# Flat layout of the split-weight buffers, with a column offset for the V slabs and the second down-projection slabs

A Trainium2 kernel in raw Bass, reviewed for correctness before it was run.

## The reference

~~~python
import math
import jax, jax.numpy as jnp
from jax import lax
import numpy as np
D_MODEL = 1024
BATCH = 1
SEQ = 512
DEPTH = 1
CHUNK = 64
MIX_WIDTH = D_MODEL
LRU_WIDTH = MIX_WIDTH // 2
ATT_WIDTH = MIX_WIDTH - LRU_WIDTH
LRU_BLOCKS = 8
LRU_BLOCK_W = LRU_WIDTH // LRU_BLOCKS
CONV_W = 4
LRU_C = 8.0
ATT_HEADS = 8
ATT_HEAD_DIM = ATT_WIDTH // ATT_HEADS
Q_BLOCK = 128
D_FF = -(-8 * D_MODEL // (3 * 256)) * 256
IN_COLS = 2 * LRU_WIDTH + 3 * ATT_WIDTH
EPS = 1e-6
def rms_norm(x, g):
    xf = x.astype(jnp.float32)
    xf = xf * lax.rsqrt(jnp.mean(xf * xf, axis=-1, keepdims=True) + EPS)
    return xf.astype(x.dtype) * g
def causal_depthwise_conv(x, w, b):
    s = x.shape[1]
    xp = jnp.pad(x, ((0, 0), (CONV_W - 1, 0), (0, 0)))
    y = b
    for i in range(CONV_W):
        y = y + xp[:, i:i + s, :] * w[i]
    return y
def block_diag_linear(x, w, b):
    bsz, s, _ = x.shape
    xb = x.reshape(bsz, s, LRU_BLOCKS, LRU_BLOCK_W)
    y = jnp.einsum('bsnc,ncd->bsnd', xb, w) + b
    return y.reshape(bsz, s, LRU_WIDTH)
def rg_lru(x, w_rg, b_rg, w_ig, b_ig, lam):
    r = jax.nn.sigmoid(block_diag_linear(x, w_rg, b_rg).astype(jnp.float32))
    i = jax.nn.sigmoid(block_diag_linear(x, w_ig, b_ig).astype(jnp.float32))
    log_a = -LRU_C * r * jax.nn.softplus(-lam.astype(jnp.float32))
    a = jnp.exp(log_a)
    mult = jnp.sqrt(-jnp.expm1(2.0 * log_a))
    bterm = mult * (i * x.astype(jnp.float32))
    def combine(e1, e2):
        a1, b1 = e1
        a2, b2 = e2
        return a1 * a2, a2 * b1 + b2
    _, h = lax.associative_scan(combine, (a, bterm), axis=1)
    return h.astype(x.dtype)
def stick_breaking_attention(q, k, v):
    bsz, s, h, dh = q.shape
    nb = s // Q_BLOCK
    scale = 1.0 / math.sqrt(dh)
    qb = q.reshape(bsz, nb, Q_BLOCK, h, dh).transpose(1, 0, 2, 3, 4)
    key_pos = jnp.arange(s)
    def one_block(args):
        q_blk, blk = args
        z = jnp.einsum('bqhd,bkhd->bhqk', q_blk, k).astype(jnp.float32) * scale
        t = blk * Q_BLOCK + jnp.arange(Q_BLOCK)
        mask = key_pos[None, :] < t[:, None]
        log_beta = jax.nn.log_sigmoid(z)
        log_1mb = jnp.where(mask, jax.nn.log_sigmoid(-z), 0.0)
        suffix = lax.cumsum(log_1mb, axis=3, reverse=True) - log_1mb
        att = jnp.where(mask, jnp.exp(log_beta + suffix), 0.0)
        return jnp.einsum('bhqk,bkhd->bqhd', att.astype(v.dtype), v)
    out = lax.map(one_block, (qb, jnp.arange(nb)))
    return out.transpose(1, 0, 2, 3, 4).reshape(bsz, s, h, dh)
def first_inputs(seed: int = 0) -> dict:
    key = jax.random.key(seed)
    ks = jax.random.split(key, 20)
    f32 = jnp.float32
    nrm = lambda k, shp, sc: jax.random.normal(k, shp, f32) * sc
    gain = lambda k, shp: 1.0 + 0.05 * jax.random.normal(k, shp, f32)
    x = jax.random.normal(ks[0], (BATCH, SEQ, D_MODEL), f32)
    u = jax.random.uniform(ks[9], (DEPTH, LRU_WIDTH), f32, 0.9, 0.999)
    a0 = u ** (1.0 / LRU_C)
    lru_lambda = jnp.log(a0) - jnp.log1p(-a0)
    return {
        "x": x,
        "norm_mix": gain(ks[1], (DEPTH, D_MODEL)),
        "w_in": nrm(ks[2], (DEPTH, D_MODEL, IN_COLS), D_MODEL ** -0.5),
        "conv_w": nrm(ks[3], (DEPTH, CONV_W, LRU_WIDTH), CONV_W ** -0.5),
        "conv_b": nrm(ks[4], (DEPTH, LRU_WIDTH), 0.01),
        "w_rg": nrm(ks[5], (DEPTH, LRU_BLOCKS, LRU_BLOCK_W, LRU_BLOCK_W), LRU_BLOCK_W ** -0.5),
        "b_rg": nrm(ks[6], (DEPTH, LRU_BLOCKS, LRU_BLOCK_W), 0.01),
        "w_ig": nrm(ks[7], (DEPTH, LRU_BLOCKS, LRU_BLOCK_W, LRU_BLOCK_W), LRU_BLOCK_W ** -0.5),
        "b_ig": nrm(ks[8], (DEPTH, LRU_BLOCKS, LRU_BLOCK_W), 0.01),
        "lru_lambda": lru_lambda,
        "norm_lru_out": gain(ks[10], (DEPTH, LRU_WIDTH)),
        "norm_att_out": gain(ks[11], (DEPTH, ATT_WIDTH)),
        "w_out": nrm(ks[12], (DEPTH, MIX_WIDTH, D_MODEL), MIX_WIDTH ** -0.5),
        "norm_ffn": gain(ks[13], (DEPTH, D_MODEL)),
        "w_ffn_in": nrm(ks[14], (DEPTH, D_MODEL, 2 * D_FF), D_MODEL ** -0.5),
        "w_ffn_out": nrm(ks[15], (DEPTH, D_FF, D_MODEL), D_FF ** -0.5),
        "norm_final": gain(ks[16], (D_MODEL,)),
    }
def first_block(x, norm_mix, w_in, conv_w, conv_b, w_rg, b_rg, w_ig, b_ig, lru_lambda,
              norm_lru_out, norm_att_out, w_out, norm_ffn, w_ffn_in, w_ffn_out, norm_final):
    bsz, s, _ = x.shape
    for l in range(DEPTH):
        h = rms_norm(x, norm_mix[l])
        u = jnp.einsum('bsd,de->bse', h, w_in[l])
        o = 0
        lru_x = u[..., o:o + LRU_WIDTH]; o += LRU_WIDTH
        lru_g = u[..., o:o + LRU_WIDTH]; o += LRU_WIDTH
        q = u[..., o:o + ATT_WIDTH].reshape(bsz, s, ATT_HEADS, ATT_HEAD_DIM); o += ATT_WIDTH
        k = u[..., o:o + ATT_WIDTH].reshape(bsz, s, ATT_HEADS, ATT_HEAD_DIM); o += ATT_WIDTH
        v = u[..., o:o + ATT_WIDTH].reshape(bsz, s, ATT_HEADS, ATT_HEAD_DIM)
        xc = causal_depthwise_conv(lru_x, conv_w[l], conv_b[l])
        hl = rg_lru(xc, w_rg[l], b_rg[l], w_ig[l], b_ig[l], lru_lambda[l])
        y_lru = jax.nn.gelu(lru_g) * hl
        y_att = stick_breaking_attention(q, k, v).reshape(bsz, s, ATT_WIDTH)
        y = jnp.concatenate([rms_norm(y_lru, norm_lru_out[l]),
                             rms_norm(y_att, norm_att_out[l])], axis=-1)
        x = x + jnp.einsum('bse,ed->bsd', y, w_out[l])
        h2 = rms_norm(x, norm_ffn[l])
        gu = jnp.einsum('bsd,df->bsf', h2, w_ffn_in[l])
        x = x + jnp.einsum('bsf,fd->bsd', jax.nn.silu(gu[..., :D_FF]) * gu[..., D_FF:], w_ffn_out[l])
    return rms_norm(x, norm_final)
CONV_WIDTH = D_MODEL // 2
CONV_GROUPS = 8
CONV_K = 3
ATTN_HEADS = 8
HEAD_DIM = 64
ATTN_WIDTH = ATTN_HEADS * HEAD_DIM
N_BRANCH = 2
FFN_HIDDEN = 2816
FFN_CONV_K = 3
IN_SPLITS = (CONV_WIDTH, CONV_WIDTH, CONV_WIDTH, ATTN_WIDTH, ATTN_WIDTH, ATTN_WIDTH, ATTN_HEADS, N_BRANCH * D_MODEL)
IN_WIDTH = sum(IN_SPLITS)
def rms_norm_2(x, g):
    x32 = x.astype(jnp.float32)
    y = x32 * lax.rsqrt(jnp.mean(x32 * x32, axis=-1, keepdims=True) + EPS)
    return y.astype(x.dtype) * g
def causal_dwconv(x, w):
    K = w.shape[0]
    S = x.shape[1]
    xp = jnp.pad(x, ((0, 0), (K - 1, 0), (0, 0)))
    y = xp[:, K - 1:K - 1 + S, :] * w[K - 1]
    for k in range(K - 1):
        y = y + xp[:, k:k + S, :] * w[k]
    return y
def forgetting_attention(q, k, v, log_f):
    B, S, H, hd = q.shape
    scale = 1.0 / np.sqrt(hd).astype(np.float32)
    F = jnp.cumsum(log_f, axis=1).transpose(0, 2, 1)
    qh = q.transpose(0, 2, 1, 3).astype(jnp.float32) * scale
    kh = k.transpose(0, 2, 1, 3).astype(jnp.float32)
    vh = v.transpose(0, 2, 1, 3).astype(jnp.float32)
    nb = S // Q_BLOCK
    q_blocks = qh.reshape(B, H, nb, Q_BLOCK, hd).transpose(2, 0, 1, 3, 4)
    fq_blocks = F.reshape(B, H, nb, Q_BLOCK).transpose(2, 0, 1, 3)
    k_pos = jnp.arange(S)
    def one_block(args):
        q_blk, fq_blk, i = args
        q_pos = i * Q_BLOCK + jnp.arange(Q_BLOCK)
        s = jnp.einsum('bhqd,bhkd->bhqk', q_blk, kh) + fq_blk[..., None] - F[:, :, None, :]
        s = jnp.where(k_pos[None, :] <= q_pos[:, None], s, -jnp.inf)
        p = jax.nn.softmax(s, axis=-1)
        return jnp.einsum('bhqk,bhkd->bhqd', p, vh)
    o = lax.map(one_block, (q_blocks, fq_blocks, jnp.arange(nb)))
    o = o.transpose(1, 0, 3, 2, 4).reshape(B, S, H * hd)
    return o.astype(q.dtype)
def second_inputs(seed: int = 0) -> dict:
    key = jax.random.key(seed)
    ks = jax.random.split(key, 16)
    f32 = jnp.float32
    L = DEPTH
    x = jax.random.normal(ks[0], (BATCH, SEQ, D_MODEL), f32)
    norm_mix_g = 1.0 + 0.02 * jax.random.normal(ks[1], (L, D_MODEL), f32)
    w_in = jax.random.normal(ks[2], (L, D_MODEL, IN_WIDTH), f32) * D_MODEL ** -0.5
    b_f = 2.0 + 0.5 * jax.random.normal(ks[3], (L, ATTN_HEADS), f32)
    b_gate = 0.02 * jax.random.normal(ks[4], (L, N_BRANCH * D_MODEL), f32)
    conv_mix_w = jax.random.normal(ks[5], (L, CONV_K, CONV_WIDTH), f32) * CONV_K ** -0.5
    w_out_conv = jax.random.normal(ks[6], (L, CONV_WIDTH, D_MODEL), f32) * CONV_WIDTH ** -0.5
    w_out_attn = jax.random.normal(ks[7], (L, ATTN_WIDTH, D_MODEL), f32) * ATTN_WIDTH ** -0.5
    w_o = jax.random.normal(ks[8], (L, D_MODEL, D_MODEL), f32) * D_MODEL ** -0.5
    norm_ffn_g = 1.0 + 0.02 * jax.random.normal(ks[9], (L, D_MODEL), f32)
    w_up = jax.random.normal(ks[10], (L, D_MODEL, 2 * FFN_HIDDEN), f32) * D_MODEL ** -0.5
    conv_ffn_w = jax.random.normal(ks[11], (L, FFN_CONV_K, 2 * FFN_HIDDEN), f32) * FFN_CONV_K ** -0.5
    w_down = jax.random.normal(ks[12], (L, FFN_HIDDEN, D_MODEL), f32) * FFN_HIDDEN ** -0.5
    norm_f_g = 1.0 + 0.02 * jax.random.normal(ks[13], (D_MODEL,), f32)
    return {"x": x, "norm_mix_g": norm_mix_g, "w_in": w_in, "b_f": b_f, "b_gate": b_gate,
            "conv_mix_w": conv_mix_w, "w_out_conv": w_out_conv, "w_out_attn": w_out_attn,
            "w_o": w_o, "norm_ffn_g": norm_ffn_g, "w_up": w_up, "conv_ffn_w": conv_ffn_w,
            "w_down": w_down, "norm_f_g": norm_f_g}
def second_block(x, norm_mix_g, w_in, b_f, b_gate, conv_mix_w, w_out_conv, w_out_attn,
              w_o, norm_ffn_g, w_up, conv_ffn_w, w_down, norm_f_g):
    B, S, _ = x.shape
    split_idx = list(np.cumsum(IN_SPLITS)[:-1])
    for l in range(DEPTH):
        h = rms_norm_2(x, norm_mix_g[l])
        proj = h @ w_in[l]
        cb, cc, cin, q, k, v, f_logit, g_logit = jnp.split(proj, split_idx, axis=-1)
        u = causal_dwconv(cc * cin, conv_mix_w[l])
        y_conv = (cb * u) @ w_out_conv[l]
        log_f = jax.nn.log_sigmoid((f_logit + b_f[l]).astype(jnp.float32))
        o = forgetting_attention(q.reshape(B, S, ATTN_HEADS, HEAD_DIM),
                                 k.reshape(B, S, ATTN_HEADS, HEAD_DIM),
                                 v.reshape(B, S, ATTN_HEADS, HEAD_DIM), log_f)
        y_attn = o @ w_out_attn[l]
        gates = jax.nn.sigmoid(g_logit + b_gate[l])
        g_conv, g_attn = jnp.split(gates, 2, axis=-1)
        x = x + (g_conv * y_conv + g_attn * y_attn) @ w_o[l]
        h = rms_norm_2(x, norm_ffn_g[l])
        up = causal_dwconv(h @ w_up[l], conv_ffn_w[l])
        a, b = jnp.split(up, 2, axis=-1)
        x = x + (jax.nn.silu(a) * b) @ w_down[l]
    return rms_norm_2(x, norm_f_g)
def setup_inputs(seed=0):
    out = dict(first_inputs(seed))
    for name, value in second_inputs(seed + 1).items():
        if name != "x":
            out[name + "_2"] = value
    return out
def reference(
    x, norm_mix, w_in, conv_w, conv_b, w_rg, b_rg, w_ig, b_ig, lru_lambda, norm_lru_out,
    norm_att_out, w_out, norm_ffn, w_ffn_in, w_ffn_out, norm_final, norm_mix_g_2, w_in_2, b_f_2,
    b_gate_2, conv_mix_w_2, w_out_conv_2, w_out_attn_2, w_o_2, norm_ffn_g_2, w_up_2,
    conv_ffn_w_2, w_down_2, norm_f_g_2,
):
    x = first_block(
        x, norm_mix, w_in, conv_w, conv_b, w_rg, b_rg, w_ig, b_ig, lru_lambda, norm_lru_out,
        norm_att_out, w_out, norm_ffn, w_ffn_in, w_ffn_out, norm_final,
    )
    return second_block(
        x, norm_mix_g_2, w_in_2, b_f_2, b_gate_2, conv_mix_w_2, w_out_conv_2, w_out_attn_2,
        w_o_2, norm_ffn_g_2, w_up_2, conv_ffn_w_2, w_down_2, norm_f_g_2,
    )
_drawn_inputs = setup_inputs
def setup_inputs(seed=0):
    import zlib
    import numpy as np
    out = dict(_drawn_inputs(seed))
    spreads = {}
    factors = {'b_rg': 8.0,
     'b_ig': 8.0,
     'norm_mix_g_2': 2.859,
     'b_gate_2': 8.0,
     'norm_ffn_g_2': 12.461,
     'norm_f_g_2': 7.704}
    for name, (base, spread) in spreads.items():
        noise = np.random.default_rng([zlib.crc32(name.encode()), seed]).standard_normal(out[name].shape)
        drawn = base * np.exp(spread * noise) if base else spread * noise
        out[name] = __import__('jax').numpy.asarray(drawn.astype(out[name].dtype))
    for name, factor in factors.items():
        out[name] = (out[name] * factor).astype(out[name].dtype)
    return out
~~~

## The kernel before

This version passed the check below.

Parts that the change does not touch are left out, as marked.

~~~python
from contextlib import ExitStack
import concourse.bass as bass
from concourse import mybir
F32 = mybir.dt.float32
F32R = mybir.dt.float32r
BF16 = mybir.dt.bfloat16
ALU = mybir.AluOpType
ACT = mybir.ActivationFunctionType
P = 128
TOKENS = 512
D = 1024
DC = D // P
TB = TOKENS // P
WIDTH = 512
WC = WIDTH // P
HEADS = 8
HD = WIDTH // HEADS
FF = 2816
FC = FF // P
EPS = 1e-6
SCALE = HD ** -0.5
MASKED = -1e30
SLAB = 2048
COLS_A = SLAB // DC
ROWS_B = SLAB // WIDTH
FFN_STEPS = FF // COLS_A
CAUSAL = sum(TOKENS - P * b for b in range(TB))
HALF = TOKENS // 2
KH = FC // 2
KEY_AT = [512, 128, 1024, 0]
QUERY_AT = [896, 1024, 512, 0]
QUERY_ORDER = [3, 2, 0, 1]
ROWS = [("norm_mix", 8), ("norm_ffn", 8), ("norm_final", 8), ("conv_w", 16), ("conv_b", 4), ("b_rg", 4),
        ("b_ig", 4), ("lru_lambda", 4), ("norm_lru_out", 4), ("norm_att_out", 4), ("norm_mix_g_2", 8),
        ("b_gate_2", 16), ("conv_mix_w_2", 12), ("norm_ffn_g_2", 8)]
AT = {}
_n = 0
FIRST_ROWS = ROWS[0][1]
for _name, _rows in ROWS:
    AT[_name] = _n
    _n += _rows
NROWS = _n
LRU_HEAD = 0
EARLY = 2
TAP_ROWS = 3 * 2 * FC // 2
SLABS = []
HOME = []
def _add(w, kind, k0, nk, c0, nc_, home=None):
    SLABS.append((w, kind, k0, nk, c0, nc_))
    HOME.append(home or ("raw", sum(h[0] == "raw" for h in HOME), 0))
    return len(SLABS) - 1
def _cols_a(w, c0, n):
    first = len(SLABS)
    for j in range(n // COLS_A):
        _add(w, "A", 0, DC, c0 + j * COLS_A, COLS_A)
    return first
SUBS = [(0, 4), (4, 4), (8, 3)]
PRODUCTS = [("x", 0, (0, 0), (0, 0)),
            ("x", 1, (0, 1), (0, 1)),
            ("raw", 0, (1, 0), (1, 0)),
            ("x", 2, (1, 1), (0, 0)),
            ("y", 0, (1, 1), (1, 0)),
            ("y", 1, (0, 1), (0, 1)),
            ("x", 3, (1, 0), (1, 1))]
N_PARTS = len(PRODUCTS) * len(SUBS)
PRODUCT_BANK = [4, 6, 4, 0, 6, 2, 0]
MIX2_ORDER = [4, 5, 6, 7, 0, 1, 2, 3]
def _seven(w):
    first = len(SLABS)
    for place, stage, (kh, nh), _ in PRODUCTS:
        for j, (k0, nk) in enumerate(SUBS):
            _add(w, "B", kh * KH + k0, nk, nh * WIDTH, WIDTH, (place, j, stage) if place != "raw" else None)
    return first
S_LX = _cols_a("w_in", 0, WIDTH)
S_LG = _cols_a("w_in", WIDTH, WIDTH)
S_Q = _cols_a("w_in", 2 * WIDTH, WIDTH)
S_K = _cols_a("w_in", 3 * WIDTH, WIDTH)
S_V = _add("w_in", "B", 0, ROWS_B, 4 * WIDTH, WIDTH)
_add("w_in", "B", ROWS_B, ROWS_B, 4 * WIDTH, WIDTH)
S_OUT_LRU = _add("w_out", "B", 0, WC, 0, WIDTH)
_add("w_out", "B", 0, WC, WIDTH, WIDTH)
S_OUT_ATT = _add("w_out", "B", WC, WC, 0, WIDTH)
_add("w_out", "B", WC, WC, WIDTH, WIDTH)
FIRST_SEVEN, LAST = 2, FFN_STEPS - 1
def _up_order():
    order = [("gate", 0), ("up", 0), ("gate", 1), ("p0", 2), ("up0", 1), ("up1", 1), ("p1", 2), ("p2", 2), ("p4", 2)]
    for i in range(FIRST_SEVEN + 1, LAST):
        order += [("p0", i), ("p3", i - 1), ("p2", i), ("p5", i - 1), ("p1", i), ("p6", i - 1), ("p4", i)]
    return order + [("gate0", LAST), ("gate1", LAST), ("p3", LAST - 1), ("p5", LAST - 1), ("up0", LAST), ("up1", LAST),
                    ("p6", LAST - 1)]
UP_ORDER = _up_order()
SUM_PLACE = [(1, 1), (0, 1), (0, 0), (1, 0)]
SUM_OF = {"p1": 0, "p5": 1, "p3": 2, "p4": 3}
PLAIN_OF = {"p0": (0, 0), "p2": (1, 0), "p6": (1, 1)}
UP_BANK = {"p0": 4, "p2": 4, "p1": 5, "p4": 5, "p3": 0, "p5": 1, "p6": 2}
LAST_GATE_BANKS, LAST_UP_BANKS, SECOND_UP_BANKS = (6, 7), (4, 3), (2, 3)
BLOCK = {"p0": (0, 0), "p1": (0, 1), "p2": (1, 0), "p3": (1, 1), "p4": (1, 1), "p5": (0, 1), "p6": (1, 0)}
NEXT_OF = {"p0": "p1", "p1": "p3", "p3": "p6", "p4": "p5"}
S_FFN = len(SLABS)
for _kind, _i in UP_ORDER:
    if _kind in ("gate", "up"):
        _add("w_ffn_in", "A", 0, DC, (FF if _kind == "up" else 0) + _i * COLS_A, COLS_A)
    elif _kind in BLOCK:
        _kh, _nh = BLOCK[_kind]
        _add("w_ffn_in", "A", _kh * WC, WC, (0 if _nh else FF) + _i * COLS_A, COLS_A, ("z", (_kind, _i), 0))
    else:
        _add("w_ffn_in", "A", int(_kind[-1]) * WC, WC, (FF if _kind[0] == "u" else 0) + _i * COLS_A, COLS_A, ("z", (_kind, _i), 0))
SECOND_HALF = HOME[S_FFN + 1][1] % 2
def up_at(kind, i):
    return S_FFN + UP_ORDER.index((kind, i))
S_DOWN = _seven("w_ffn_out")
F_AT = 6 * WIDTH
# ... lines 113 to 125 left out
MIX_COLS = [WIDTH, 2 * WIDTH, 0, F_AT + HEADS, F_AT + HEADS + WIDTH, F_AT + HEADS + D, F_AT + HEADS + D + WIDTH]
MIXES, FIRST_GATE = len(MIX_COLS), 3
MIX_ORDER = _mix_order()
OUT_BANKS = (6, 7)
S_MIX = len(SLABS)
# ... lines 131 to 136 left out
def mix_at(kind, i):
    return S_MIX + MIX_ORDER.index((kind, i))
S_V2 = _add("w_in_2", "B", 0, ROWS_B, 5 * WIDTH, WIDTH)
_add("w_in_2", "B", ROWS_B, ROWS_B, 5 * WIDTH, WIDTH)
S_OA2 = _add("w_out_attn_2", "B", 0, WC, 0, WIDTH)
_add("w_out_attn_2", "B", 0, WC, WIDTH, WIDTH)
S_O2 = _cols_a("w_o_2", 0, D)
SECOND_SEVEN = 3
# ... lines 145 to 151 left out
SECOND_UP_ORDER = _second_up_order()
X_NORMAL_AT = {("p0", 1): (0, 1), ("p4", 1): (2, 3, 4), ("p0", 2): (5, 6, 7)}
LO_ORDER = (0, 3, 2, 1)
SEVENS = LAST - FIRST_SEVEN
SECOND_SEVENS = LAST - SECOND_SEVEN
PAIRS = SEVENS + MIXES
SKIP_AHEAD = ("z", ("p0", 7), 1)
SUM_ROWS = [10, 8, 20, 4]
LAST_CONV_BANKS = (3, 2)
S_UP = len(SLABS)
# ... lines 162 to 172 left out
N_SLABS = len(SLABS)
W_AT, W_PREV = [], []
_at = 0
_owner = [-1] * 4
for _s in range(N_SLABS):
    _n = SLAB // 2 if SLABS[_s][3] * SLABS[_s][5] <= SLAB // 2 else SLAB
    if HOME[_s] == SKIP_AHEAD:
        _at = (_at + SLAB // 2) % (2 * SLAB)
    W_AT.append(_at)
    _parts = range(_at // (SLAB // 2), (_at + _n) // (SLAB // 2))
    W_PREV.append(max([_owner[_p] for _p in _parts] + W_PREV[-1:]))
    for _p in _parts:
        _owner[_p] = _s
    _at = (_at + _n) % (2 * SLAB)
SECOND_FREES = {_e: [_s for _s in range(S_UP + 2, S_DOWN2 + 2) if W_PREV[_s] == _e] for _e in range(S_UP, S_DOWN2)}
MIX_FREES = {_e: [_s for _s in range(S_F2, S_OA2) if W_PREV[_s] == _e] for _e in range(S_Q2, S_V2)}
UP_FREES = {_e: [_s for _s in range(S_FFN + 2, S_DOWN + 2) if W_PREV[_s] == _e] for _e in range(S_FFN, S_DOWN)}
CHAIN = ("p0", "p1", "p3", "p6")
# ... lines 191 to 196 left out
def z_chain(i, stage):
    return (i - (FIRST_SEVEN, SECOND_SEVEN, 0)[stage]) % 3
def _z_landed(kind, i, stage):
    if kind in CHAIN:
        return ("xz_in" if kind == "p0" else "xz_added"), z_chain(i, stage)
    if kind == "out":
        return (("rz_in", 1), ("second_in", 0), ("rz_in", 0))[i]
    if kind == "f":
        return "second_in", 1
    if i == 1 and stage == 0:
        return "second_in", int(kind[-1])
    half = z_half(kind, i, stage)
    if kind == "p5":
        return "yz_added", half
    return ("rz_in" if kind in ("p2", "gate0", "gate1") else "yz_in"), half
Z_LANDED, _uses = {}, {}
for _s in range(N_SLABS):
    if HOME[_s][0] == "z":
        _key = _z_landed(*HOME[_s][1], HOME[_s][2])
        _uses[_key] = _uses.get(_key, 0) + 1
        Z_LANDED[_s] = _key, 16 * _uses[_key]
GROUP = []
_g = -1
for _s in range(N_SLABS):
    _inner = (_s in (S_V + 1, S_V2 + 1)
              or S_FFN + 1 < _s < S_DOWN
              or S_Q2B < _s < S_V2
              or S_DOWN <= _s < S_DOWN + N_PARTS and _s not in (S_DOWN, S_DOWN + 9)
              or S_UP + 2 * SECOND_SEVEN - 1 < _s < S_DOWN2
              or S_DOWN2 <= _s and _s not in (S_DOWN2, S_DOWN2 + 9))
    _g += not _inner
    GROUP.append(_g)
def src_count(q):
    return q + 1 - (WC if q >= C_M2 else 0)
def bank_of(g):
    if g == GROUP[S_F2]:
        return OUT_BANKS[0]
    if g == GROUP[S_Q2B]:
        return bank_of(GROUP[S_K2 + 1])
    return 2 if g == GROUP[S_Q2] else 4 * (g % 2)
def head_bank(h):
    return 5 - 3 * (h % 2)
def pair_bank(c):
    return c % 2
EARLY_PARTS = {3: [(0, 0)], 4: [(0, 2)], 5: [(1, 0), (1, 2)]}
EARLY_ADDED = {5: 0, 7: 1}
def _shares_count(g):
    s = GROUP.index(g)
    return s < S_LG or S_Q <= s < S_FFN or S_K2 <= s < S_O2
EVICTED_BEFORE = [sum(_shares_count(k) for k in range(g)) for g in range(GROUP[-1] + 1)]
def freed(g):
    s = GROUP.index(g)
    if S_LG <= s < S_Q:
        return "lg_ready", 2 * (s - S_LG + 1)
    if S_FFN <= s < S_DOWN:
        return ("ffn_up" if s > S_FFN else "ffn_gate"), 2
    if S_DOWN <= s < S_K2:
        return "src_ready", src_count(C_MIX2 + (WC if s == S_DOWN else 2 * WC) - 1)
    if S_O2 <= s < S_UP:
        return "src_ready", src_count(C_UP2 + 2 * (s - S_O2) + 1)
    if S_UP <= s < S_DOWN2:
        return "up_scaled", 2 * (s - S_UP + 1)
    return "evicted", 1 + EVICTED_BEFORE[g]
K_EVICTED = 1 + EVICTED_BEFORE[GROUP[S_K]]
C_MIX, C_LRU, C_ATT, C_FFN, C_MIX2, C_Z2, C_O2, C_M2, C_UP2, C_QUARTERS = 0, 8, 12, 16, 24, 32, 36, 40, 48, 56
N_MIX, N_LRU, N_ATT, N_FFN, N_FINAL, N_MIX2, N_FFN2 = range(7)
SQ_FIRST = [0, 8, 12, 16, 24, 25, 40]
SQ_DONE = [8, 12, 16, 24, 39, 40, 48]
RSTD_AT = [0, 1, 2, 0, 1, 2, 0]
TURN = [0, 1, 2, 3, 5, 4, 6]
UNITS = [(0, 0), (1, 0), (0, 1), (1, 1), (2, 1), (3, 1), (2, 0), (3, 0)]
def two_blocks(nc, t, out):
    with ExitStack() as ctx:
        def sb(name, shape, dt=F32, where=None):
            return (where or ctx).enter_context(nc.sbuf_tensor(name, shape, dt))
        def sem(name):
            return ctx.enter_context(nc.semaphore(name))
        x_base = (nc.sbuf_base + 31) // 32 * 32
        xT = sb("xT", [P, DC, TOKENS])
        raw = sb("raw", [P, 2, SLAB])
        w_hi = sb("w_hi", [P, 2, SLAB], F32R)
        w_lo = sb("w_lo", [P, 2, SLAB], F32R)
        scratch_base = (nc.sbuf_base + 31) // 32 * 32
        tmp = sb("tmp", [P, 6, TOKENS])
        rstd = sb("rstd", [P, 3, TOKENS])
        acc = tmp[:, 2:4]
        sq = tmp[:, 4:6]
        par = sb("par", [P, NROWS + 2 * TAP_ROWS])
        ident = sb("ident", [P, P])
        ones = sb("ones", [P, P])
        neg_ones = sb("neg_ones", [P, P], F32R)
        neg_tri = sb("neg_tri", [P, P], F32R)
        ident_bf = sb("ident_bf", [P, P], BF16)
        mask_kq = sb("mask_kq", [P, P], BF16)
        mask_qk = sb("mask_qk", [P, P], BF16)
        small = sb("small", [P, 64])
        decay = sb("decay", [P, WC])
        f_bias = sb("f_bias", [HEADS, 1])
        eps = sb("eps", [P, 2])
        gain_both = sb("gain_both", [P, DC])
        act_scope = ExitStack()
        act_base = nc.sbuf_base
        act_hi = sb("act_hi", [P, DC, TOKENS], F32R, act_scope)
        act_lo = sb("act_lo", [P, DC, TOKENS], F32R, act_scope)
        scope = ExitStack()
        hid = sb("hid", [P, FC, TOKENS], F32, scope)
        part_hi = sb("part_hi", [P, KH * HALF], F32R, scope)
        part_lo = sb("part_lo", [P, KH * HALF], F32R, scope)
        x_buf = [sb("x_buf0", [P, SLAB], F32, scope), sb("x_buf1", [P, SLAB], F32, scope),
                 sb("x_buf2", [P, 3 * WIDTH], F32, scope)]
        hid_at = act_base + 8 * DC * TOKENS
        s_at = hid_at + 4 * FC * TOKENS
        xg = nc.alloc_sbuf_tensor_at("xg", [P, DC, TOKENS], F32, offset=hid_at + 4 * 12 * TOKENS)
        s_hi = [nc.alloc_sbuf_tensor_at(f"s_hi{k}", [P, WC * HALF], F32R, offset=s_at + d) for k, d in enumerate((0, 8192, 28672, 36864))]
        s_lo = [nc.alloc_sbuf_tensor_at(f"s_lo{k}", [P, WC * HALF], F32R, offset=s_at + 4096 + d) for k, d in enumerate((0, 8192, 28672, 36864))]
        xz = [nc.alloc_sbuf_tensor_at(f"xz{k}", [P, SLAB // 2], F32, offset=s_at + 16384 + 4096 * k) for k in range(3)]
        scratch = nc.alloc_sbuf_tensor_at("scratch", [P, 9, TOKENS], F32, offset=scratch_base)
        y_last = nc.alloc_sbuf_tensor_at("y_last", [P, 3 * WIDTH], F32, offset=x_base)
        y_buf = [nc.alloc_sbuf_tensor_at("y_buf0", [P, SLAB], F32, offset=act_base + 4 * DC * TOKENS),
                 nc.alloc_sbuf_tensor_at("y_buf1", [P, SLAB], F32, offset=act_base + 4 * DC * TOKENS + 4 * SLAB),
                 nc.alloc_sbuf_tensor_at("y_buf2", [P, 3 * WIDTH], F32, offset=act_base + 4 * 3 * WIDTH)]
        scope.close()
        lx = sb("lx", [P, WC, TOKENS], F32, scope)
        inner = ExitStack()
        soft_hi = sb("soft_hi", [P, 2, CAUSAL], F32R, inner)
        inner.close()
        lg = sb("lg", [P, WC, TOKENS], F32, scope)
        xc = sb("xc", [P, WC, TOKENS], F32, scope)
        xin = sb("xin", [P, TB, D], F32, inner)
        first_rows = sb("first_rows", [FIRST_ROWS, P], F32, inner)
        rows = sb("rows", [NROWS - FIRST_ROWS, P], F32, inner)
        tap_rows = sb("tap_rows", [TAP_ROWS, 2, P], F32, inner)
        inner.close()
        qT = sb("qT", [P, WC, TOKENS], F32, scope)
        kT = sb("kT", [P, WC, TOKENS], F32, scope)
        v = sb("v", [P, TB, WIDTH], F32, scope)
        k_odd = sb("k_odd", [P, WC, TOKENS], F32, scope)
        gate_bd = sb("gate_bd", [P, 2, WC, P], F32, inner)
        gate_t = sb("gate_t", [P, 2, TOKENS], F32, inner)
        gate_i = sb("gate_i", [P, 2, TOKENS], F32, inner)
        root_t = sb("root_t", [P, 2, TOKENS], F32, inner)
        lru_rc = sb("lru_rc", [P, TOKENS], F32, inner)
        lru_a = sb("lru_a", [P, TOKENS], F32, inner)
        inner.close()
        stick = sb("stick", [P, 2, CAUSAL], F32, inner)
        soft = sb("soft", [P, 2, CAUSAL], F32, inner)
        att = sb("att", [P, 2, CAUSAL], F32, inner)
        inner.close()
        sb("stick_place", [P, 2, CAUSAL], F32, inner)
        soft_lo = sb("soft_lo", [P, 2, CAUSAL], F32R, inner)
        inner.close()
        scope.close()
        m_hi = sb("m_hi", [P, DC, TOKENS], F32R, inner)
        inner.close()
        q2 = sb("q2", [P, WC, TOKENS], F32, scope)
        k2 = sb("k2", [P, WC, TOKENS], F32, scope)
        v2 = sb("v2", [P, TB, WIDTH], F32, scope)
        fsum = sb("fsum", [HEADS, 2, TOKENS], F32, inner)
        inner.close()
        gc = sb("gc", [P, DC, TOKENS], F32, scope)
        s2_at = hid_at + 4 * 20 * TOKENS
        s2_hi = [nc.alloc_sbuf_tensor_at(f"s2_hi{k}", [P, WC * HALF], F32R, offset=s2_at + 8192 * k) for k in range(4)]
# ... lines 359 to 386 left out
        f_rows = nc.dram_tensor("f_rows", (HEADS, TOKENS), F32, kind="Internal").ap()
        psum = ctx.enter_context(nc.psum_tensor("psum", [P, 8, TOKENS], F32))
# ... lines 389 to 438 left out
        f_abs = sem("f_abs")
        pair_made, first_tap = sem("pair_made"), sem("first_tap")
        pad_zeroed, odd_copied, k_padded = sem("pad_zeroed"), sem("odd_copied"), sem("k_padded")
        q_pad_zeroed, q_odd_copied, q_padded = sem("q_pad_zeroed"), sem("q_odd_copied"), sem("q_padded")
        ms2_ready, f_pre, f_exp, f_ln, f_sum = sem("ms2_ready"), sem("f_pre"), sem("f_exp"), sem("f_ln"), sem("f_sum")
        f_stored, negf_in = sem("f_stored"), sem("negf_in")
        gate_pre, gate_ready = sem("gate_pre"), sem("gate_ready")
        s_done, s_max, p_exp, p_ready2, pt_done, pt_ready = sem("s_done"), sem("s_max"), sem("p_exp"), sem("p_ready2"), sem("pt_done"), sem("pt_ready")
        pv2_done = sem("pv2_done")
        up_scaled, up_tap, up_conv, up_silu = sem("up_scaled"), sem("up_tap"), sem("up_conv"), sem("up_silu")
        up_mid = sem("up_mid")
        up_hidden = sem("up_hidden")
        xn_gained, xn_scaled = sem("xn_gained"), sem("xn_scaled")
        xn_inverse = sem("xn_inverse")
        xn_turned, xn_ready, xn_sum, xn_root, xn_out, stored = sem("xn_turned"), sem("xn_ready"), sem("xn_sum"), sem("xn_root"), sem("xn_out"), sem("stored")
        def col(name, j, n=P):
            return par[0:n, AT[name] + j:AT[name] + j + 1]
        def tap_col(tap, chunk):
            return par[:, bass.ds(chunk + (NROWS + tap * 2 * FC), 1)]
        z_sems = {"xz_in": xz_in, "xz_added": xz_added, "rz_in": rz_in, "yz_in": yz_in, "yz_added": yz_added, "second_in": second_in}
        def mix_chain(i):
            place = v2[:, 0:2] if i % 3 == 0 else v2[:, 2:4] if i % 3 == 1 else gc[:, 0:2] if i == 2 else rstd[:, 0:2]
            return place.rearrange("p a n -> p (a n)")
        def mix_result(i, nh):
            at = 0 if nh else 2
            if i < FIRST_GATE:
                return (conv_p[:, at:at + 2], conv_u[:, at:at + 2], gc[:, 4 + at:6 + at])[i]
            if (i, nh) == (MIXES - 2, 0):
                return tmp[:, 0:2]
            at += 4 * ((i - FIRST_GATE) % 2)
            return (gc if i < FIRST_GATE + 2 else ga)[:, at:at + 2]
        def xg2_block(kh, th):
            return xg2[:, kh * WC:(kh + 1) * WC, th * HALF:(th + 1) * HALF]
        def home(s, n):
            place, at, stage = HOME[s]
            if place == "z":
                kind, i = at
                if kind in CHAIN:
                    return (mix_chain(i) if stage == 2 else xz[z_chain(i, stage)])[:, 0:n]
                if kind == "f":
                    return mix_chain(1)[:, 0:n]
                if kind == "out":
                    return (raw[:, 1, SLAB // 2:], tmp[:, 0:2].rearrange("p a n -> p (a n)"), raw[:, 0, SLAB // 2:])[i][:, 0:n]
                if i == 1 and stage == 0:
                    half, a = SECOND_HALF, int(kind[-1]) * (SLAB // 2)
                else:
                    half, a = z_half(kind, i, stage), SLAB // 2 if kind in ("p2", "gate0", "gate1") else 0
                return raw[:, half, a:a + n]
            if place == "raw":
                return raw[:, at % 2, 0:n]
            if s >= S_DOWN2 and (place, at) == ("y", 2):
                return y_last[:, 0:n]
            return (x_buf if place == "x" else y_buf)[at][:, 0:n]
        def landed(s, step=0):
            place, at, stage = HOME[s]
            if place == "z":
                (name, j), count = Z_LANDED[s]
                return z_sems[name][j], count
            if place == "raw":
                return raw_in[at % 2], 16 * (at // 2 + 1 + step)
            second = s >= S_DOWN2
            if stage == 0:
                return (x_chain if place == "x" else y_chain)[at], 16 + 16 * second
            if place == "x":
                return x_added[at], 16 * (stage + 3 * second)
            return y_added[at], 16 * (stage + second)
        def quarter(n):
            kh, th = PRODUCTS[n // 3][3]
            k0, nk = SUBS[n % 3]
            return hid[:, kh * KH + k0:kh * KH + k0 + nk, th * HALF:(th + 1) * HALF]
        def xg_block(kh, th):
            return xg[:, kh * WC:(kh + 1) * WC, th * HALF:(th + 1) * HALF]
        def part_view(x, n):
            k0, nk = SUBS[n % 3]
            return x[:, k0 * HALF:(k0 + nk) * HALF].rearrange("p (k n) -> p k n", k=nk)
        def down_count(s):
            if S_DOWN <= s < S_K2:
                return s - S_DOWN + 1
            return s - S_DOWN2 + 1 + N_PARTS if s >= S_DOWN2 else 0
        def w_at(x, s, a, n):
            return x.rearrange("p a n -> p (a n)")[:, W_AT[s] + a:W_AT[s] + a + n]
        gates, gate_conv, rest_2, kept_1 = scratch[:, 2:4], scratch[:, 4:6], scratch[:, 0], scratch[:, 8]
        def kept_0(i):
            return scratch[:, 1 if i == LAST - 1 else 7 if i % 2 else 6]
        def ups(i):
            return hid[:, 2 * i + 2:2 * i + 4] if i < LAST - 1 else scratch[:, 6:8]
        def act_block(x, kh, th):
            return x[:, kh * WC:(kh + 1) * WC, th * HALF:(th + 1) * HALF]
        def sum_block(k):
            return hid[:, SUM_ROWS[k]:SUM_ROWS[k] + 2].rearrange("p a n -> p (a n)").rearrange("p (k n) -> p k n", k=WC)
        QUARTERS = [(0, 0), (1, 0), (1, 1), (0, 1)]
        def hid_block(i, th):
            return hid[:, 2 * i:2 * i + 2, th * HALF:(th + 1) * HALF]
        def pair(x):
            return x.rearrange("p (m n) -> p m n", m=2)
        block = ctx.enter_context(nc.Block())
        @block.sync
        def _(sp):
            def load_slab(s, i=None):
                w, kind, k0, nk, c0, nc_ = SLABS[s]
                step = 0 if i is None else i
                place, at, _ = HOME[s]
                if place == "raw" and at >= 2:
                    sp.wait_ge(w_lo_ready, HOME.index(("raw", at - 2, 0)) + 1 + 2 * step)
                src = t[w][0].rearrange("(k p) n -> p k n", p=P)[:, k0:k0 + nk]
                src = src[:, :, c0:c0 + nc_] if i is None else src[:, :, bass.ds(i * COLS_A + c0, COLS_A)]
                dst = home(s, nk * nc_).rearrange("p (k n) -> p k n", k=nk)
                sp.dma_start(dst, src).then_inc(landed(s)[0], 16)
            load_slab(0)
            x_rows = t["x"][0].rearrange("(b p) d -> p b d", p=P)
            for b in range(TB):
                sp.dma_start(xin[:, b, :], x_rows[:, b, :]).then_inc(x_in[b], 16)
            load_slab(1)
            r = 0
            for name, n in ROWS[1:]:
                src = t[name]
                flat = src[0] if len(src.shape) > 1 else src
                if len(flat.shape) == 2:
                    flat = flat.rearrange("a b -> (a b)")
                sp.dma_start(rows[r:r + n, :], flat.rearrange("(r c) -> r c", c=P)).then_inc(row_in, 16)
                r += n
            taps = t["conv_ffn_w_2"][0].rearrange("k (c p) -> (k c) p", p=P)
            for j in range(2):
                sp.dma_start(tap_rows[:, j, :], taps[j * TAP_ROWS:(j + 1) * TAP_ROWS, :]).then_inc(row_in, 16)
            sp.dma_start(f_bias[:, :], t["b_f_2"].rearrange("a h -> h a")).then_inc(row_in, 16)
            load_slab(2)
            sp.wait_ge(bd_zeroed, 1)
            for g, name in enumerate(("w_rg", "w_ig")):
                for e in range(2):
                    src = t[name][0].rearrange("(c e) i o -> e i c o", e=2)
                    sp.dma_start(gate_bd[64 * e:64 * e + 64, g, :, 64 * e:64 * e + 64], src[e]).then_inc(bd_in, 16)
            for s in range(3, S_FFN):
                load_slab(s)
            for s in (S_FFN, S_FFN + 1, up_at("gate", 1)):
                load_slab(s)
            load_slab(up_at("p0", FIRST_SEVEN))
            sp.wait_ge(w_lo_ready, S_FFN + 2)
            for kind in ("up0", "up1"):
                load_slab(up_at(kind, 1))
            for i in range(FIRST_SEVEN, LAST):
                for kind in ("p0", "p2", "p4"):
                    if (kind, i) == ("p0", FIRST_SEVEN):
                        continue
                    if kind == "p0":
                        if i >= FIRST_SEVEN + 3:
                            sp.wait_ge(w_lo_ready, up_at("p6", i - 3) + 1)
                    elif i >= FIRST_SEVEN + 2:
                        sp.wait_ge(w_lo_ready, up_at("p2" if kind == "p2" else "p5", i - 2) + 1)
                    else:
                        sp.wait_ge(w_lo_ready, up_at("up1" if SECOND_HALF == i % 2 else "gate", 1) + 1)
                    load_slab(up_at(kind, i))
            for kind, was, i in (("gate0", "p2", LAST - 2), ("gate1", "p2", LAST - 1), ("up0", "p5", LAST - 2), ("up1", "p5", LAST - 1)):
                sp.wait_ge(w_lo_ready, up_at(was, i) + 1)
                load_slab(up_at(kind, LAST))
            for s in range(S_DOWN, S_K2):
                place, at, stage = HOME[s]
                if stage:
                    continue
                if s == S_DOWN:
                    sp.wait_ge(w_lo_ready, up_at("p6", LAST - 1) + 1)
                    sp.wait_ge(slab_done, up_at("p5", LAST - 1) + 1)
# ... lines 600 to 634 left out
            sp.wait_ge(w_lo_ready, mix_at("p5", MIXES - 2) + 1)
            load_slab(S_V2)
            sp.wait_ge(w_lo_ready, mix_at("p5", MIXES - 1) + 1)
            for s in range(S_V2 + 1, S_UP + 2 * SECOND_SEVEN):
                load_slab(s)
            sp.wait_ge(slab_done, S_UP)
# ... lines 641 to 794 left out
        def _(act):
            A = nc.scalar.activation
            state = {"sq": 0}
            def split_w(s, i=None, last=False):
                if s >= N_SLABS:
                    return
                step = 0 if i is None else i
                n = SLABS[s][3] * SLABS[s][5] if i is None else SLAB
                act.wait_ge(*landed(s, step))
                if s >= 2:
                    act.wait_ge(slab_done, W_PREV[s] + 1 + step * 2)
                h = n // 2 if down_count(s) else 0
                if h:
                    A(w_at(w_hi, s, 0, h), home(s, n)[:, 0:h], ACT.Copy).then_inc(w_hi_half, 1)
                A(w_at(w_hi, s, h, n - h), home(s, n)[:, h:n], ACT.Copy).then_inc(w_hi_ready, 1)
            def square(src, scale=1.0):
                n = state["sq"]
# ... lines 812 to 839 left out
            A(small[:, 4:8], small[:, 0:4], ACT.Exp, scale=-1.0).then_inc(lam_exp, 1)
            for s in range(0, S_V + 1):
                if s == S_V:
                    root(N_LRU, psum[:, 6])
                split_w(s + 2)
# ... lines 845 to 875 left out
            def att_operand(c):
                act.wait_ge(src_ready, C_ATT + c + 1)
                square(qT[:, c])
                split_act(C_ATT + c, act_hi[:, WC + c], qT[:, c], col("norm_att_out", c), S_V + 2)
            def weights(h):
                act.wait_ge(suffix_done, h + 1)
                if h == 2:
                    act.wait_ge(slab_done, S_V + 2)
                if h >= 3 and h != 6:
                    act.wait_ge(pv_done, h - 1 if h % 2 else 2)
# ... lines 886 to 892 left out
            weights(0)
            split_w(S_V + 3)
            for h in range(HEADS):
                if 1 < h + 1 < HEADS:
# ... lines 897 to 899 left out
                if LRU_HEAD <= h < LRU_HEAD + WC:
                    c = h - LRU_HEAD
                    act.wait_ge(lru_scaled, c + 1)
                    split_act(C_LRU + c, act_hi[:, c], lx[:, c], col("norm_lru_out", c), S_V + 2)
                if h >= 3 and h % 2:
                    att_operand((h - 3) // 2)
# ... lines 906 to 1043 left out
            for s in range(S_F2, S_MIX):
                for f in MIX_FREES[s]:
                    split_w(f)
            for e in range(S_MIX, S_V2):
                kind, i = MIX_ORDER[e - S_MIX]
                if kind in ("p0", "p1"):
# ... lines 1050 to 1182 left out
            for e in range(S_UP + 2 * SECOND_SEVEN + 1, S_DOWN2):
# ... lines 1184 to 1186 left out
                if kind in ("p0", "p1", "p2") and (kind, i) != ("p0", SECOND_SEVEN + 1):
                    keep_second(kind, i)
                if kind == "p0" and i > SECOND_SEVEN + 1 or kind == "gate0":
                    up_taps(i - 2)
                if (kind, i) == ("up0", LAST):
# ... lines 1192 to 1203 left out
                if (kind, i) == ("p0", SECOND_SEVEN + 1):
                    quarter_hi(3)
                if kind == "p0" and i > SECOND_SEVEN + 1 or kind == "gate0":
                    gate_silu(i - 2)
                if kind == "p1" and i > SECOND_SEVEN:
# ... lines 1209 to 1267 left out
        def _(dve):
            V = nc.vector
# ... lines 1270 to 1281 left out
            def split_w(s, i=None):
                if s >= N_SLABS:
                    return
                step = 0 if i is None else i
                n = SLABS[s][3] * SLABS[s][5] if i is None else SLAB
                h = n // 2 if down_count(s) else 0
                if h:
                    dve.wait_ge(w_hi_half, down_count(s))
                    V.tensor_tensor(w_at(w_lo, s, 0, h), home(s, n)[:, 0:h], w_at(w_hi, s, 0, h).bitcast(F32),
                                    ALU.subtract).then_inc(w_lo_half, 1)
                dve.wait_ge(w_hi_ready, s + 1 + 2 * step)
                V.tensor_tensor(w_at(w_lo, s, h, n - h), home(s, n)[:, h:n], w_at(w_hi, s, h, n - h).bitcast(F32),
                                ALU.subtract).then_inc(w_lo_ready, 1)
            def split_act(q, hi, lo, src, gain=None):
# ... lines 1296 to 1374 left out
            inverse(N_MIX)
            for s in range(S_LX, S_V):
                finished(s)
                for j in range(2):
# ... lines 1379 to 1402 left out
            inverse(N_LRU)
            finished(S_V)
            split_w(S_V + 2)
            def head_columns(h):
                b = head_bank(h)
# ... lines 1408 to 1423 left out
            for b in (2, 3):
                V.tensor_scalar(v[:, b], bank(S_V + 1, b), small[:, 32 + b:33 + b], None, ALU.mult).then_inc(v_read, 1)
            log_part(0)
            for c in range(WC):
                V.tensor_tensor(lx[:, c], lx[:, c], R(N_LRU), ALU.mult).then_inc(lru_scaled, 1)
            dve.wait_ge(lru_scaled, WC)
            finished(S_V + 1)
            for b in (0, 1):
                ins = V.tensor_scalar(v[:, b], bank(S_V + 1, b), small[:, 32 + b:33 + b], None, ALU.mult)
            free(ins)
            log_part(1)
            split_w(S_V + 3)
            for h in range(HEADS):
                if LRU_HEAD < h <= LRU_HEAD + WC:
# ... lines 1438 to 1776 left out
            def gated(c):
                settle()
                V.tensor_tensor(conv_u[:, c:c + 2], conv_u[:, c:c + 2], gc[:, 4 + c:6 + c], ALU.mult).then_inc(src_ready, 2)
            for e in range(S_MIX, S_V2):
                kind, i = MIX_ORDER[e - S_MIX]
                finished(e)
# ... lines 1783 to 1839 left out
            for b in (2, 3):
                V.tensor_scalar(v2[:, b], bank(S_V2 + 1, b), small[:, 52 + b:53 + b], None, ALU.mult).then_inc(v_read, 1)
            for h in range(HEADS):
                if h + 1 < HEADS:
                    largest(h + 1)
                if h == 0:
                    finished(S_V2 + 1)
                    for b in (0, 1):
                        ins = V.tensor_scalar(v2[:, b], bank(S_V2 + 1, b), small[:, 52 + b:53 + b], None, ALU.mult)
                    free(ins)
                    split_w(S_OA2 + 1)
# ... lines 1851 to 2003 left out
            for e in range(S_UP + 2 * SECOND_SEVEN + 1, S_DOWN2):
# ... lines 2005 to 2029 left out
                if kind == "p4" and i > SECOND_SEVEN:
                    up_one(i - 1)
                if kind == "p0" and i > SECOND_SEVEN + 1 or kind == "gate0":
                    up_two(i - 2)
                if kind == "p2" and i > SECOND_SEVEN + 1 or kind == "gate1":
                    hidden_rows(i - 2)
                if (kind, i) == ("gate1", LAST):
# ... lines 2037 to 2120 left out
        def _(pe):
# ... lines 2122 to 2144 left out
            def w_part(s, k, c0, n):
                at = k * SLABS[s][5] + c0
                return w_at(w_hi, s, at, n), w_at(w_lo, s, at, n)
            def act_part(chunk, t0=0, n=TOKENS):
                return act_hi[:, chunk, t0:t0 + n], act_lo[:, chunk, t0:t0 + n]
# ... lines 2150 to 2200 left out
            for tb in range(TB):
                pe.wait_ge(x_in[tb], 16)
                for c in range(DC):
# ... lines 2204 to 2206 left out
                    if tb == TB - 1:
                        ins.then_inc(x_turned, 1)
            for s in range(S_V):
                if s == 0:
                    pe.wait_ge(src_ready, 2)
# ... lines 2212 to 2281 left out
            turn_row(rstd[:, 0], 7)
            slab_v(S_V, 0, lambda k: sum_squares(N_LRU, 6) if k == ROWS_B - 1 else None)
            wait_freed(GROUP[S_V] - 1)
            pe.wait_ge(root_done, N_LRU + 1)
            pe.wait_ge(row_read, 1)
            scores_kq(0)
            wait_w(S_V + 1)
            for tb in (2, 3, 0, 1):
                if tb == 1:
                    pe.wait_ge(v_read, 2)
                    scores_kq(1)
                for k in range(ROWS_B):
                    ins = product(psum[:, bank_of(GROUP[S_V]) + tb], act_part(ROWS_B + k, tb * P, P), w_part(S_V + 1, k, 0, WIDTH),
                                  False, k == ROWS_B - 1)
                if tb == 3:
                    ins.then_inc(v_half, 1)
            ins.then_inc(slab_done, 1)
            suffix(0)
            wait_freed(GROUP[S_V])
            for h in range(1, HEADS):
                if h + 1 < HEADS:
# ... lines 2303 to 2550 left out
            pe.wait_ge(z_rest, PAIRS)
            slab_v(S_V2, 0, first=(0, 2, 3, 1), ahead=lambda tb: pe.wait_ge(z_rest2 if tb == 1 else z_rest, PAIRS))
            pe.wait_ge(z_m0, PAIRS)
            pe.wait_ge(z_n1, PAIRS)
            scores_qk(0)
            wait_w(S_V2 + 1)
            for tb in (2, 3, 0, 1):
                if tb == 1:
                    pe.wait_ge(v_read, 4)
                    scores_qk(1)
                for k in range(ROWS_B):
                    ins = product(psum[:, bank_of(GROUP[S_V2]) + tb], act_part(ROWS_B + k, tb * P, P), w_part(S_V2 + 1, k, 0, WIDTH),
                                  False, k == ROWS_B - 1)
                if tb == 3:
# ... lines 2565 to 2573 left out
            for h in range(1, HEADS):
# ... lines 2575 to 2580 left out
                if h == 1:
                    wait_freed(GROUP[S_V2])
                if h % 2 == 0:
                    values_qk(h - 2)
# ... lines 2585 to 2669 left out
NAMES = ["x", "norm_mix", "w_in", "conv_w", "conv_b", "w_rg", "b_rg", "w_ig", "b_ig", "lru_lambda", "norm_lru_out",
# ... lines 2671 to 2673 left out
def kernel(**inputs):
# ... lines 2675 to 2679 left out
    for name in NAMES:
        a = np.ascontiguousarray(inputs[name])
        arrays[f"in_{name}"] = a
        tensors[name] = nc.dram_tensor(f"in_{name}", a.shape, mybir.dt.from_np(a.dtype), kind="ExternalInput").ap()
    out = nc.dram_tensor("out", (1, TOKENS, D), F32, kind="ExternalOutput").ap()
# ... lines 2685 to 2688 left out
~~~

## The change

The two buffers that hold the high and low halves of every weight slab become flat rows with a small pad, in place of two slab-sized planes. `w_at` now places the V slabs of both blocks and all slabs of the second down projection 16 columns later than the rest. Since writers and readers all address the buffers through `w_at`, each slab should be written and read at the same moved place, and the pad should hold the tail of the highest slab.

~~~diff
--- before.py
+++ after.py
@@ -22,8 +22,9 @@
 MASKED = -1e30
 SLAB = 2048
 COLS_A = SLAB // DC
 ROWS_B = SLAB // WIDTH
+MOVED = 16
 FFN_STEPS = FF // COLS_A
 CAUSAL = sum(TOKENS - P * b for b in range(TB))
 HALF = TOKENS // 2
 KH = FC // 2
@@ -273,10 +274,10 @@
             return ctx.enter_context(nc.semaphore(name))
         x_base = (nc.sbuf_base + 31) // 32 * 32
         xT = sb("xT", [P, DC, TOKENS])
         raw = sb("raw", [P, 2, SLAB])
-        w_hi = sb("w_hi", [P, 2, SLAB], F32R)
-        w_lo = sb("w_lo", [P, 2, SLAB], F32R)
+        w_hi = sb("w_hi", [P, 2 * SLAB + 2 * MOVED], F32R)
+        w_lo = sb("w_lo", [P, 2 * SLAB + 2 * MOVED], F32R)
         scratch_base = (nc.sbuf_base + 31) // 32 * 32
         tmp = sb("tmp", [P, 6, TOKENS])
         rstd = sb("rstd", [P, 3, TOKENS])
         acc = tmp[:, 2:4]
@@ -515,9 +516,10 @@
             if S_DOWN <= s < S_K2:
                 return s - S_DOWN + 1
             return s - S_DOWN2 + 1 + N_PARTS if s >= S_DOWN2 else 0
         def w_at(x, s, a, n):
-            return x.rearrange("p a n -> p (a n)")[:, W_AT[s] + a:W_AT[s] + a + n]
+            at = W_AT[s] + (MOVED if s in (S_V, S_V + 1, S_V2, S_V2 + 1) or s >= S_DOWN2 else 0)
+            return x[:, at + a:at + a + n]
         gates, gate_conv, rest_2, kept_1 = scratch[:, 2:4], scratch[:, 4:6], scratch[:, 0], scratch[:, 8]
         def kept_0(i):
             return scratch[:, 1 if i == LAST - 1 else 7 if i % 2 else 6]
         def ups(i):
~~~

## The check

The check is the build for the chip, then a run in the instruction-level simulator with its race detector on. The run must end, and the outputs must be finite and agree with the reference within bounds. The ways it can end:

A. it passes
B. a data race: two accesses to the same memory (SBUF, PSUM or DRAM) that nothing orders, a PSUM bank conflict among them
C. a semaphore race: a wait that different increments can meet, or an increment or clear that is not ordered with a wait and can change what the wait sees
D. deadlock or hang: instructions wait on each other for ever, whether the build finds the cycle, the simulator stops, or the run times out
E. NaN or inf turns up in an output or on the way
F. wrong values: finite, but they differ from the reference by more than the check allows
G. a read of memory that was never written or still holds another tile's data, or an access out of bounds
H. the build refuses the kernel: no space, an operand or instruction that the hardware rules do not allow, or a check of the builder such as low-precision accumulation
I. the chip stops the program with an error

## The review, before the run

**What changes.** `w_hi` and `w_lo` are a two-slab ring. ACT writes `w_hi`, DVE writes `w_lo`, and PE reads both. Slab lifetimes are tracked by `W_AT`, `_owner` and `W_PREV`, in parts of `SLAB // 2` = 1024 columns. The change moves some slabs by 16 columns inside `w_at` only. The ownership table still believes they sit at `W_AT[s]`.

**Least trusted place: entry into `S_V`.** `COLS_A` is 256, so the slab numbers are:
- `S_LX` = 0, 1
- `S_LG` = 2, 3
- `S_Q` = 4, 5
- `S_K` = 6, 7
- `S_V` = 8, 9
- `S_OUT_LRU` = 10

All of these have 2048 columns, so `W_AT[s]` is `2048 * (s % 2)`.
- Slab 7, unmoved, occupies columns 2048..4095.
- Slab 8 used to occupy 0..2047 and now occupies 16..2063.
- Columns 2048..2063 therefore belong to both. They are slab 7's k = 0 chunk, output columns 0..15.

**What orders slab 8's write.** ACT reaches `split_w(8)` in the loop pass s = 6 (`split_w(s + 2)`). It waits on `landed(8)` and on `act.wait_ge(slab_done, W_PREV[s] + 1 + step * 2)`.
- `W_PREV[8]` is 6, so the wait is `slab_done >= 7`: slab 6 is finished and slab 7 is not.
- The load of slab 8 waits only for `w_lo_ready >= 7`, which is slab 6's raw half. That says nothing about slab 7's matmuls.
- `down_count(8)` is 0, so one ACT copy writes all of 16..2063.

PE signals slab 6 and goes on to slab 7, whose k = 0 products read `w_hi` and `w_lo` at 2048..2063. No visible wait puts ACT's copy after those reads. Ordering them would take `slab_done >= 8`.

**The same overlap elsewhere.**
- In `w_lo`, DVE's subtract for slab 8 waits for `w_hi_ready >= 9` and follows `finished(6)`. It may run while PE reads slab 7's low half.
- DVE's split of slab 7 reads `w_hi` at 2048..2063, and the slab 6 conditions do not clearly order that read before ACT's slab 8 copy.

**The way out of the V slabs is sound.** Slab 9 occupies 2064..4111, disjoint from slab 8, and waits for slab 7. Slab 10 at 0..2047 waits for slab 8 and does not touch slab 9. Slab 11 waits for slab 9.

**Second V pair and `S_DOWN2`.** Some numbering lines are left out. A moved pair that starts at 0 collides with the slab that held 2048 before it. One that starts at 2048 puts its second slab on 16..2063, against the unmoved successor at 2048, which waits only for the first. `S_DOWN2` is moved to the end of the kernel, so at most its entry is exposed. These may add further faults, but slab 8 is enough.

**Checked and found safe.**
- Bounds: the last moved column is 4111, and the buffers have 4128.
- Alignment: 16 fp32 columns are 64 bytes, so operands stay element aligned.
- Shapes: `x[:, at + a:at + a + n]` is the same 2-D view as before, and the visible users go through `w_at`.
- Space: the buffers grow by 256 bytes per partition in total. The first scope sums to about 211,000 bytes, and the Trainium skill's SBUF page gives about 208 KiB usable. The peak of the left-out scopes is not visible.
- Neighbours: `scratch_base` is taken after `w_lo`, so aliases by offset follow the growth.
- Uninitialised reads: each slab is read exactly where it was written.
- Semaphores: no wait or increment changes, so there is no new hang or count fault.
- PSUM: unchanged.

**Values.** If slab 8 wins, 16 output columns of the K projection get V weights for 128 input rows. PE reads that chunk at the start of slab 7, while the overlapping columns lie at the end of slab 8's copy. The simulated numbers may therefore come out right. The unordered pair exists either way, and the race detector is on.

Chances: A 3%, B 90%, C 1%, D 1%, E 0.5%, F 2.5%, G 0.5%, H 1.5%, I 0%.

Forecast: B

## The result

The version failed with a data race.

~~~text
RaceCondition: Single-core race (core 0)
WRITE(w_hi) without proper synchronization with prior op READ(w_hi) which is DVE instruction #86, but this WRITE is only synchronized with DVE instructions through #83.
Prior Instruction I-2798 : DVE TensorTensor wait:S[w_hi_ready]>=8 out=[dt.float32r@w_lo_set+2048:[[4128, 128], [1, 2048]]] in=[dt.float32@raw_set+2048:[[4096, 128], [1, 2048]], dt.float32@w_hi_set+2048:[[4128, 128], [1, 2048]]] op=AluOpType.subtract  update:S[w_lo_ready]++1
Current Instruction I-862 : ACT Activation wait:S[slab_done]>=7 out=[dt.float32r@w_hi_set+16:[[4128, 128], [1, 2048]]] in=[dt.float32@raw_set:[[4096, 128], [1, 2048]], 0, 1, 0] func=ActivationFunctionType.Copy  update:S[w_hi_ready]++1
~~~

## The repair

A later version passed the same check. Against the failing version:

~~~diff
--- before.py
+++ after.py
@@ -269,20 +269,20 @@
 def two_blocks(nc, t, out):
     with ExitStack() as ctx:
         def sb(name, shape, dt=F32, where=None):
             return (where or ctx).enter_context(nc.sbuf_tensor(name, shape, dt))
         def sem(name):
             return ctx.enter_context(nc.semaphore(name))
         x_base = (nc.sbuf_base + 31) // 32 * 32
         xT = sb("xT", [P, DC, TOKENS])
         raw = sb("raw", [P, 2, SLAB])
-        w_hi = sb("w_hi", [P, 2 * SLAB + 2 * MOVED], F32R)
-        w_lo = sb("w_lo", [P, 2 * SLAB + 2 * MOVED], F32R)
+        w_hi = sb("w_hi", [P, 2 * SLAB + 4 * MOVED], F32R)
+        w_lo = sb("w_lo", [P, 2 * SLAB + 4 * MOVED], F32R)
         scratch_base = (nc.sbuf_base + 31) // 32 * 32
         tmp = sb("tmp", [P, 6, TOKENS])
         rstd = sb("rstd", [P, 3, TOKENS])
         acc = tmp[:, 2:4]
         sq = tmp[:, 4:6]
         par = sb("par", [P, NROWS + 2 * TAP_ROWS])
         ident = sb("ident", [P, P])
         ones = sb("ones", [P, P])
         neg_ones = sb("neg_ones", [P, P], F32R)
@@ -511,19 +511,20 @@
             return xg[:, kh * WC:(kh + 1) * WC, th * HALF:(th + 1) * HALF]
         def part_view(x, n):
             k0, nk = SUBS[n % 3]
             return x[:, k0 * HALF:(k0 + nk) * HALF].rearrange("p (k n) -> p k n", k=nk)
         def down_count(s):
             if S_DOWN <= s < S_K2:
                 return s - S_DOWN + 1
             return s - S_DOWN2 + 1 + N_PARTS if s >= S_DOWN2 else 0
         def w_at(x, s, a, n):
-            at = W_AT[s] + (MOVED if s in (S_V, S_V + 1, S_V2, S_V2 + 1) or s >= S_DOWN2 else 0)
+            at = W_AT[s] + (2 * MOVED if W_AT[s] >= SLAB else 0)
+            at += MOVED if s in (S_V, S_V + 1, S_V2, S_V2 + 1) or s >= S_DOWN2 else 0
             return x[:, at + a:at + a + n]
         gates, gate_conv, rest_2, kept_1 = scratch[:, 2:4], scratch[:, 4:6], scratch[:, 0], scratch[:, 8]
         def kept_0(i):
             return scratch[:, 1 if i == LAST - 1 else 7 if i % 2 else 6]
         def ups(i):
             return hid[:, 2 * i + 2:2 * i + 4] if i < LAST - 1 else scratch[:, 6:8]
         def act_block(x, kh, th):
             return x[:, kh * WC:(kh + 1) * WC, th * HALF:(th + 1) * HALF]
         def sum_block(k):
~~~

## Which parts matter

Each of these was run through the same check:

- only the part of the repair at lines 278 to 279 (from `w_hi = sb("w_hi", [P, 2 * SLAB + 2 * MOVED], F32R)`) of the failing version: failed with a data race, as before
- only the part of the repair at lines 520 to 520 (from `at = W_AT[s] + (MOVED if s in (S_V, S_V + 1, S_V2, S_V2 + 1) or s >= S`) of the failing version: was refused by the build ("IndexError: slice (Some(2096), Some(4144), None) for dimension 1 is out of range [0, 4128] for [128, 4128] /   line 797, in two_blocks: @block.scalar /   line 847, in _: split_w(s + 2)")

## Why

**The fault.** The change moves some slabs inside `w_at` and leaves the ownership arithmetic alone: `at = W_AT[s] + (MOVED if s in (S_V, S_V + 1, S_V2, S_V2 + 1) or s >= S_DOWN2 else 0)`. `W_AT` and `W_PREV` still describe a ring of parts of 1024 columns, with full slabs at 0 and at 2048. The 32 columns of pad sit at the end of the buffer, not between the two halves.

**The arithmetic.** Slabs 0 to 7 are the LX, LG, Q and K pairs, and `S_V` is 8. All have 2048 columns. Slab 7 occupies 2048..4095. Slab 8 has `W_AT` 0, and with the 16 added columns it occupies 16..2063. The two share columns 2048..2063. `W_PREV[8]` is 6, because the table gives slab 8 only the parts below 2048.

**The order of events.** ACT reaches slab 8 in trip s = 6 of its loop, at `split_w(s + 2)`.
- `act.wait_ge(slab_done, W_PREV[s] + 1 + step * 2)` becomes `slab_done` >= 7. This is the wait printed on the current instruction, whose output starts at `w_hi_set+16`. It covers PE through slab 6.
- `act.wait_ge(*landed(s, step))` waits for a load that itself waited for `w_lo_ready` >= 7. It covers DVE through slab 6's subtract.

The prior instruction waits for `w_hi_ready` >= 8. That is `s + 1` for s = 7, so it is DVE's subtract for slab 7. It reads 2048 columns from `w_hi_set+2048`. Neither wait covers it, so ACT's write of 2048..2063 may come before DVE has read those columns. The tool says the same: the write is synchronised with DVE only through #83, and the read is #86.

**The repair.** `at = W_AT[s] + (2 * MOVED if W_AT[s] >= SLAB else 0)`, followed by `at += MOVED ...`, puts a gap of 32 columns between the halves. A full slab in the lower half lies at 0..2047 or 16..2063. One in the upper half lies at 2080..4127 or 2096..4143. A move of 16 can no longer reach the other half, so the old `W_PREV` waits are correct again. This cures the fault: the shared bytes are gone and no wait is changed.

The two buffer lines supply only the space. The highest slab now ends at 4144 columns, and the failing version had 4128.

The part runs bear this out. The larger buffers alone gave the same kind of failure, a data race. The new `w_at` alone was refused with an `IndexError` for the slice 2096 to 4144. That slice is slab 9, which has `W_AT` 2048. Both parts are needed, for different reasons. By this arithmetic `3 * MOVED` of pad would also hold every slab (not run).

**Not settled.** The report names one pair. Three other overlaps may also have raced in the failing version:
- PE's reads of slab 7 against the same write
- the same columns of `w_lo`
- the second V pair

No run reports them separately. The repaired version passed the whole check.

## On a chip

Yes, it could do harm: the Trainium skill's architecture overview says that engines run independently and that unsynchronised access to the same memory is a real hazard, and the printed waits do not order this pair. If ACT wrote first, DVE would subtract V-slab values from K-slab weights in 16 columns of slab 7's first chunk. No run shows how often the timing would allow that, and columns 2048..2063 lie at the end of ACT's copy.

## The review in hindsight

The forecast was right. The deciding step was placing slab 8 at 16..2063 against slab 7 at 2048..4095 and working out the wait as `slab_done >= 7`, which leaves slab 7 uncovered. The run printed exactly that wait and that offset.

One weak point is a hedge. The review led with PE's reads of slab 7, which no run refutes. It put DVE's read of `w_hi`, the pair the tool reported, last under "The same overlap elsewhere", with the hedge "do not clearly order". It had already noted that slab 8's load waits for `w_lo_ready >= 7`. Slab 7's subtract is the one that raises that semaphore to 8, so the DVE read could have been called unordered by the visible waits just as firmly as PE's.

The remark that the simulated numbers might come out right is neither confirmed nor refuted, since the race detector stopped the run.

## What to carry to other kernels

When a change shifts where ring slots lie, recompute the byte range of each slot against every slot still live, not only against the one its wait names. A pad at the end of a buffer answers the bounds check and does nothing for slots that now cross an inner boundary; those need room between them, or waits that also cover the new neighbour. List every engine that touches the shared bytes, including one that only reads them to produce another buffer, and compare the exact semaphore value each wait requires.
